# A change to a kernel

A Trainium2 kernel in raw Bass. Each change is traced through the code before it is run; then its result is given, and at the end why.

## The inputs

From the reference program:

~~~python
D_MODEL = 1024
BATCH = 1
SEQ = 256
DEPTH = 2
HEAD_DIM = 64
ATTN_SCALE = HEAD_DIM ** -0.5
ROPE_THETA = 10000.0
Q_BLOCK = 128
NEG_INF = -1e30
NORM_EPS = 1e-6
A_HEADS = D_MODEL // (4 * HEAD_DIM)
A_KV_HEADS = max(1, A_HEADS // 2)
A_WINDOW = 128
B_HEADS = D_MODEL // (4 * HEAD_DIM)
B_KV_HEADS = 1
CMP_STRIDE = 16
CMP_LEN = 2 * CMP_STRIDE
CMP_HIDDEN = 4 * HEAD_DIM
SLC_LEN = 64
SLC_TOPK = 16
NSA_WINDOW = 512
SLC_FORCED_SCORE = 1e9
C_HEAD_DIM = 128
C_HEADS = D_MODEL // (2 * C_HEAD_DIM)
CONV_WIDTH = 4
GDN_CHUNK = 64
D_FF_RAW = -(-8 * D_MODEL // 3)
D_FF = -(-D_FF_RAW // 256) * 256
A_Q = A_HEADS * HEAD_DIM
A_KV = A_KV_HEADS * HEAD_DIM
B_Q = B_HEADS * HEAD_DIM
B_KV = B_KV_HEADS * HEAD_DIM
B_GATES = 3 * B_HEADS
C_QK = C_HEADS * C_HEAD_DIM
MIX_WIDTH = A_Q + B_Q + C_QK
IN_SPLITS = (A_Q, A_KV, A_KV, B_Q, B_KV, B_KV, B_KV, B_KV, B_KV, B_KV, B_GATES, 3 * C_QK, C_QK, C_HEADS, C_HEADS)
IN_WIDTH = sum(IN_SPLITS)
N_HEADS = 16
A_HEADS_2 = 8
def setup_inputs(seed=0):
    out = dict(first_inputs(seed))
    for name, value in second_inputs(seed + 1).items():
        if name != "x":
            out[name + "_2"] = value
    return out
def setup_inputs(seed=0):
    import zlib
    import numpy as np
    out = dict(_drawn_inputs(seed))
    spreads = {}
    factors = {'attn_sinks': 5.828,
     'cmp_pe_k': 8.0,
     'cmp_pe_v': 3.861,
     'idx_k_norm_2': 3.211,
     'ffn_norm_2': 2.752,
     'conv_b_2': 2.769,
     'final_norm_2': 2.835}
    for name, (base, spread) in spreads.items():
        noise = np.random.default_rng([zlib.crc32(name.encode()), seed]).standard_normal(out[name].shape)
        drawn = base * np.exp(spread * noise) if base else spread * noise
        out[name] = jnp.asarray(drawn.astype(out[name].dtype))
    for name, factor in factors.items():
        out[name] = (out[name] * factor).astype(out[name].dtype)
    return out
~~~

## The kernel

This version passes the check below. Parts that the changes do not touch are left out, as marked.

~~~python
import concourse.bass as bass
from concourse import mybir
from contextlib import ExitStack
F32 = mybir.dt.float32
F32R = mybir.dt.float32r
ALU = mybir.AluOpType
ACT = mybir.ActivationFunctionType
AX = mybir.AxisListType
P = 128
S = 256
QT = S // P
D = 1024
KT = D // P
# ... lines 14 to 18 left out
CH = 512
HALF = KT * CH // 2
# ... lines 21 to 23 left out
ADA_FIRST = 2 * D // CH
SLOTS = 3
# ... lines 26 to 29 left out
N_CMP = S // 16 - 1
# ... lines 31 to 35 left out
NORM_AHEAD = 3
DEPTH = 3
LEVELS = 7
# ... lines 39 to 41 left out
MOD_COL = 256
# ... lines 43 to 65 left out
def hybrid_then_mixture(nc, xT, c, vec1, vec2, consts, dist, table, ada, w_mix, w_tok, w_cmp, w_out, w_gu, w_dn,
                        even_in, even_tail, odd_in, w_o2, w_up2, w_dn2, y, bias_dram,
                        bias_wide):
    phases = {}
    halves = []
    count = dict(chunk=0, event=0, tile=0)
    chunk_end = []
    ada_at = []
# ... lines 74 to 76 left out
        ph = phases[name] = dict(n0=count["chunk"], e0=count["event"], t0=count["tile"], u0=len(halves), chunks=len(kinds),
                                 at=[], kinds=kinds, tile_event=[])
        for j, kind in enumerate(kinds):
# ... lines 80 to 121 left out
    phase("down0", DOWN, FT * P // 2)
    phase("odd", ["columns", "tokens"] + ["columns"] * 3 + ["tokens"])
    phase("o1", OUT)
# ... lines 125 to 130 stand in the diff
    late = [u for l in range(L1) for u in range(phases[f"out{l}"]["u0"], phases[f"out{l}"]["u0"] + AHEAD)]
    norm_input = [None, "out0", "dn0", "out1", "dn1", None, "o0", "down0", "o1", "down1"]
    in_place = 4
# ... lines 134 to 142 left out
    with ctx:
# ... lines 144 to 148 left out
        ring = sb("ring", [P, SLOTS, KT * CH])
# ... lines 150 to 163 left out
        mod = sb("mod", [P, L1, 48])
        gain = sb("gain", [P, L1, 2, KT])
# ... lines 166 to 185 left out
        h_lo = split_part("h_lo", "h", 0, KT, S)
        mix_lo = split_part("mix_lo", "mix", 0, KT, S)
        hi_T = split_part("hi_T", "lg", 0, KT, S)
# ... lines 189 to 247 left out
        acc = view(18432, 2, CH)
# ... lines 249 to 263 left out
        bank = ctx.enter_context(nc.psum_tensor("bank", [P, 8, 512], F32))
# ... lines 265 to 268 left out
        def vec(l, name):
            at, n = V1[name]
            return v1[:, l, at:at + n]
# ... lines 272 to 284 left out
        first_in = sem("first_in")
        consts_in = sem("consts_in")
        half_in_first = sem("half_in_first")
        first_hi_ready = [sem(f"first_hi_ready{u}") for u in range(2)]
        first_lo_ready = [sem(f"first_lo_ready{u}") for u in range(2)]
# ... lines 290 to 292 left out
        slot_in = [sem(f"slot_in{s}") for s in range(SLOTS)]
        gemm_ready = sem("gemm_ready")
# ... lines 295 to 308 left out
        acc_ready = sem("acc_ready")
        rows_ready = sem("rows_ready")
        mod_ready = sem("mod_ready")
        late_in = [sem(f"late_in{half}") for half in range(2)]
        mod_read = sem("mod_read")
# ... lines 314 to 319 left out
        std_ready = sem("std_ready")
        hn_ready = sem("hn_ready")
        h_hi_ready = sem("h_hi_ready")
# ... lines 323 to 328 left out
        h_ready = sem("h_ready")
# ... lines 330 to 395 left out
        dve_chain = sem("dve_chain")
# ... lines 397 to 410 left out
        def hybrid_units(l):
# ... lines 412 to 422 left out
            def both(v):
# ... lines 424 to 445 left out
        def biased_units(q0, k0, v0, groups, bset, g0, sel, step=2):
# ... lines 447 to 478 left out
        def _(sp):
            sp.dma_start(c_in[:, :], c).then_inc(c_loaded, 16)
            def load(n, src, size):
                if n >= SLOTS:
                    kind, value = chunk_end[n - SLOTS]
                    sp.wait_ge(gemm_ready if kind == "event" else rows_ready, value)
                sp.dma_start(ring[:, n % SLOTS, 0:size], src).then_inc(slot_in[n % SLOTS], 16)
            def load_phase(name, src, per_chunk, size):
                ph = phases[name]
                n0, e0, chunks = ph["n0"], ph["e0"], ph["chunks"]
# ... lines 489 to 491 left out
                if turns > 1:
                    with sp.Fori(0, turns) as i:
                        for j in range(SLOTS):
                            sp.wait_ge(gemm_ready, i * (SLOTS * per_chunk) + e0 + per_chunk * (j + 1))
                            sp.dma_start(ring[:, (n0 + j) % SLOTS, 0:size].rearrange("p (a n) -> p a n", a=1),
                                         src[bass.ds(i * SLOTS + SLOTS + j, 1)].rearrange("a p n -> p a n"))\
                                .then_inc(slot_in[(n0 + j) % SLOTS], 16)
                    done = SLOTS * (turns + 1)
                else:
                    done = min(SLOTS, chunks)
                for j in range(done, chunks):
                    load(n0 + j, src[j], size)
            full = KT * CH
            def load_ada(m):
                load(ada_at[m], ada[m], full)
            for l in range(L1):
                if l == 0:
# ... lines 509 to 528 stand in the diff
                        for dst, src in ((cn[:, CN_FIRST:CNW], consts[:, CN_FIRST:CNW]),
                                         (v1[:, :, V1_FIRST:V1W], vec1[:, :, V1_FIRST:V1W])):
                            sp.dma_start(dst, src).then_inc(consts_in, 16)
                load(phases[f"tok{l}"]["n0"], w_tok[l], KT * TOKW)
                for j, at in enumerate(phases[f"in{l}"]["at"]):
                    size = KT * CMP_AT if j == 1 else full
                    load(at, w_mix[l][3 + j][:, 0:size], size)
# ... lines 536 to 539 left out
                if l == 0:
                    sp.dma_start(v2[:, :, :], vec2).then_inc(vec2_in, 16)
                    sp.wait_ge(tab_out, 16)
# ... lines 543 to 549 left out
            sp.wait_ge(wide_out, 16)
            sp.wait_ge(gemm_freed, phases["first"]["t0"])
            sp.dma_start(bias2[:, 0, :, :], skewed(0)).then_inc(bias_in, 16)
# ... lines 553 to 566 left out
        def _(pe):
            def chunk_in(n):
                pe.wait_ge(slot_in[n % SLOTS], 16 * (n // SLOTS + 1))
# ... lines 570 to 577 left out
            def split_half(u, cols):
                n, at, size, _ = halves[u]
                hi = hi_part(u, size).rearrange("p (k n) -> p k n", n=cols)
                lo = w_lo[:, n % SLOTS, at:at + size].rearrange("p (k n) -> p k n", n=cols)
                return hi, lo
            def half_in(u):
                pe.wait_ge(w_lo_ready, u + 1)
            def three(out, w_parts, x_parts, start, stop):
                (wh, wl), (xh, xl) = w_parts, x_parts
                nc.tensor.matmul(out, wh, xh, start=start, stop=False)
                nc.tensor.matmul(out, wh, xl, start=False, stop=False)
                return nc.tensor.matmul(out, wl, xh, start=False, stop=stop)
            def channel_tile(out, w, col, src, k0=0, ks=KT, width=P):
                (wh, wl), (xh, xl) = w, src
                for k in range(ks):
                    last = three(out, (wh[:, k, col:col + width], wl[:, k, col:col + width]),
                                 (xh[:, k0 + k, :], xl[:, k0 + k, :]), k0 + k == 0, k0 + k == KT - 1)
                return last
            def normalised(first):
                def wait(k):
                    pe.wait_ge(h_ready, first + k + 1)
                return wait
# ... lines 600 to 607 stand in the diff
                        last = three(bank[:, m, 0:S], (wh[:, k, cs], wl[:, k, cs]), (xh[:, k, :], xl[:, k, :]),
# ... lines 609 to 614 stand in the diff
                for k in range(ks):
                    last = three(out, (xh[:, k0 + k, qs], xl[:, k0 + k, qs]), (wh[:, k, lo:hi], wl[:, k, lo:hi]),
                                 k0 + k == 0, k0 + k == KT - 1)
                return last
# ... lines 619 to 628 stand in the diff
                        tile_free(name, 0)
                        first_tiles(w, src, ready)
                        continue
                    for m in range(cols // P):
# ... lines 633 to 644 stand in the diff
            def tokens_chunk(name, nn, j, first_bank=0, parts=(0, 1), between=None):
                for part in parts:
                    u = phases[name]["u0"] + 2 * nn + part
                    half_in(u)
                    w = split_half(u, CH // 2)
                    for qt in range(QT):
# ... lines 651 to 654 left out
                        if part == 1 or qt == QT - 1:
                            last.then_inc(gemm_ready, 1)
                        if between and qt == 0:
                            between()
            def norm_sums(n):
                for k in range(KT):
                    if n in added:
                        if 0 < k < KT - 2:
                            continue
                        if k == 0:
                            pe.wait_ge(sq_added, added.index(n) + 1)
# ... lines 666 to 672 left out
            def stream_on(count, src=cn[:, 0:CH]):
                for _ in range(count):
                    nc.tensor.matmul(bank[:, 6, :], const("ones"), src, start=True, stop=True)
            def ada_dots(m, to, i, count):
                chunk_in(ada_at[m])
                w = ring[:, ada_at[m] % SLOTS, :].rearrange("p (k n) -> p k n", k=KT)
                one_column = slice(COLS - 1 - i, 2 * COLS - 1 - i)
                for k in range(KT):
                    rows = slice(COLS * (k % 4), COLS * (k % 4) + COLS)
                    last = nc.tensor.matmul(bank[rows, to, :], c_wide[:, k, one_column], w[:, k, :],
# ... lines 683 to 693 stand in the diff
                pe.wait_ge(acc_ready, m + 1)
                for t in range(4):
                    rows = slice(COLS * t, COLS * t + COLS)
                    last = nc.tensor.matmul(bank[rows, to, 0:P], one_row[:, COLS - 1 - i:2 * COLS - 1 - i],
                                            late_sums[:, m % 2, t * P:t * P + P], start=i == 0, stop=i == count - 1,
                                            tile_position=(0, COLS * t))
                last.then_inc(mod_ready, 1)
            def turn_late(group):
                pe.wait_ge(late_copied, group + 1)
                nc.tensor.transpose(bank[:, 7, LATE_COL:LATE_COL + P], acc[:, 0, 0:P], ident).then_inc(late_turned, 1)
# ... lines 704 to 714 left out
                    last = nc.tensor.matmul(bank[:, U["bank"] + s // 2, (s % 2) * S:(s % 2) * S + U["w"]],
                                            U["q"][s], U["k"][s], start=True, stop=True)
# ... lines 717 to 728 left out
            def values(u):
                U = units[u]
                pe.wait_ge(pt_ready, u + 1)
                if U["start"] and evacs_before(u):
                    pe.wait_ge(o_evac, evacs_before(u))
                tiles = key_tiles(u)
                for heads in U["pv"]:
                    for kt, n in tiles:
                        for lo, hi, rows, col, v in heads:
                            last = nc.tensor.matmul(
                                bank[rows, 6, col * P:(col + hi - lo) * P], v(kt), pT[0:n, u % 2, kt, lo * P:hi * P],
                                start=U["start"] and kt == 0, stop=U["end"] and kt == tiles[-1][0])
                last.then_inc(pv_done, 1)
# ... lines 742 to 762 left out
            def log_decays(l):
# ... lines 764 to 766 left out
                for ch in range(NCH):
                    last = nc.tensor.matmul(bank[:, 4 + ch // 4, (ch % 4) * P:(ch % 4) * P + P], gB[:, ch, :], upper,
                                            start=True, stop=True)
# ... lines 770 to 776 stand in the diff
                    pe.wait_ge(consts_in, 16 * 2)
                token_major(l, 0)
                columns_chunk(conv_name, 2, 8, src, parts=(1,))
                for qt in range(QT):
                    tile_free(f"tok{l}", qt)
                for part in range(2):
                    u = phases[f"tok{l}"]["u0"] + part
                    half_in(u)
                    for qt in range(QT):
                        last = token_tile(bank[:, qt, 0:TOKW], split_half(u, TOKW), 0, TOKW, src, qt,
                                          KT // 2 * part, KT // 2)
                        if part == 1 or qt == QT - 1:
                            last.then_inc(gemm_ready, 1)
# ... lines 790 to 967 left out
            def out_half(l, half, k0, k1):
                ph = phases[f"out{l}"]
                half_in(ph["u0"] + half)
                wh, wl = split_half(ph["u0"] + half, CH // 2)
                for m in range(2):
                    cs = slice(m * P, m * P + P)
# ... lines 974 to 978 left out
            def unsplit_chunk(name, n):
                ph = phases[name]
                done = KT * wide.index(name) + min(wide.index(name) + 1, L1)
# ... lines 982 to 985 left out
                for k in range(KT):
                    pe.wait_ge(unscaled_ready, done + k + 1)
                    for t in (2, 3, 0, 1):
                        if k == 0 and t == 1:
                            pe.wait_ge(gemm_freed, ph["t0"])
                        cs = slice(t % 2 * P, t % 2 * P + P)
# ... lines 992 to 1028 left out
            def down(name, done):
                ph = phases[name]
                def part_sum(j, part):
                    u = ph["u0"] + (j + 2 * part if j < 2 else 2 * j + part)
                    half_in(u)
                    wh, wl = split_half(u, P)
                    both, right = bank[:, 4 + j % 3, :], bank[:, 4 + j % 3, S:2 * S]
# ... lines 1036 to 1043 left out
                    last.then_inc(gemm_ready, 1)
                def next_modulation(j):
                    if name == "dn0" and j in NEXT_ADA:
                        if j == NEXT_ADA[0]:
                            pe.wait_ge(mod_read, 2)
# ... lines 1049 to 1052 left out
                pe.wait_ge(hidden_ready, done - 5)
# ... lines 1054 to 1056 left out
                pe.wait_ge(hidden_ready, done)
# ... lines 1058 to 1065 left out
                        if name == "dn0" and j == KT - 1 and part == 0:
                            turn_late(1)
            pe.wait_ge(tables_in, 16 * 2)
            for a in range(2):
# ... lines 1070 to 1086 stand in the diff
                    pe.wait_ge(mod_read, 4)
                    norm_sums(n)
                    stream_on(4)
                pe.wait_ge(tab_copied, 2)
                m = ADA_L * l + ADA_FIRST
# ... lines 1092 to 1096 left out
            def woven_halves(t0, h0):
                def taken(tiles):
                    pe.wait_ge(gemm_freed, t0 + tiles)
                def columns_half(i, j):
                    half_in(h0 + i)
                    w = split_half(h0 + i, CH // 2)
                    for m in range(2):
                        taken(max(j + m - 2, 0))
                        channel_tile(bank[:, WOVEN[(j + m) % 3], 0:S], w, m * P, (hi_T, h_lo)).then_inc(gemm_ready, 1)
                def tokens_half(i, j, part):
                    half_in(h0 + i)
                    w = split_half(h0 + i, CH // 2)
                    for qt in range(QT):
# ... lines 1110 to 1113 left out
                        if part == 1 or qt == QT - 1:
                            last.then_inc(gemm_ready, 1)
                return taken, columns_half, tokens_half
            def out_part(l, half, k0, k1, tiles=(0, 1)):
                out = phases[f"o{l}"]
                half_in(out["u0"] + half)
                wh, wl = split_half(out["u0"] + half, CH // 2)
                for m in tiles:
# ... lines 1122 to 1124 left out
                    cs = slice(m * P, m * P + P)
# ... lines 1126 to 1178 left out
                nc.tensor.matmul(bank[:, 6, 0:S], const("halves"), tmp[:, 0, :], start=True, stop=True)\
# ... lines 1180 to 1330 left out
        def _(act):
            ch = Chain(act, act_chain)
            def norm_squares(n, scale=None, shift=None):
# ... lines 1334 to 1338 left out
                for j in range(4):
# ... lines 1340 to 1355 left out
                    if scale is not None:
                        if j == 0 and shift is not None:
                            nc.scalar.activation(unscaled[:, :, S], shift, ACT.Copy).then_inc(unscaled_ready, 1)
# ... lines 1359 to 1361 left out
                act.wait_ge(ssq_ready, own_gap.index(n) + 1)
                nc.scalar.activation(std[:, :], bank[:, 7, 0:S], ACT.Sqrt, bias=const("eps"), scale=1.0 / D)\
                    .then_inc(std_ready, 1)
                if scale is not None:
                    unscaled_tiles(3)
                elif ph:
# ... lines 1368 to 1375 stand in the diff
                    else:
                        ins = nc.scalar.activation(hi_T[:, k, :], h[:, k, :], ACT.Identity, bias=shift[:, k:k + 1])
                    ins.then_inc(h_hi_ready, 1)
            def high(u, turn=None, late_now=False):
                if u >= len(halves) or u in unsplit or ((u in late or u in own_home) and not late_now):
                    return
                n, at, size, _ = halves[u]
                slot, arrived = n % SLOTS, 16 * (n // SLOTS + 1)
                if at == 0:
                    act.wait_ge(slot_in[slot], arrived if turn is None else turn * 16 + arrived)
                if u in own_home:
                    act.wait_ge(scores_ready, stages[own_home[u]][0] + 4)
                elif u >= AHEAD:
                    used = halves[u - AHEAD * (2 if u - AHEAD in unsplit else 1)][3]
                    act.wait_ge(gemm_ready, used if turn is None else turn * (4 * SLOTS) + used)
                nc.scalar.activation(hi_part(u, size), ring[:, slot, at:at + size], ACT.Copy)\
# ... lines 1392 to 1411 stand in the diff
                nc.scalar.activation(dst, src, func).then_inc(gemm_freed, 1)
            def exps(u):
                U, b = units[u], units[u]["b"]
# ... lines 1415 to 1428 left out
            def take_conv(l, t):
                act.wait_ge(gemm_ready, phases[f"conv{l}"]["tile_event"][t])
                nc.scalar.activation(conv_in[:, t, 3:3 + S], bank[:, t % 4, 0:S], ACT.Copy)
                nc.scalar.activation(conv[:, t, :], bank[:, t % 4, 0:S], ACT.Copy,
                                     scale=vec(l, "conv")[:, 36 + t:37 + t]).then_inc(gemm_freed, 1)
            def four(ap):
                return ap.rearrange("p (a n) -> p a n", a=4)
            def rows_of(l, part):
                for cc in range(2):
# ... lines 1438 to 1446 left out
                    else:
                        for i in range(GH):
                            at = 160 + GH * cc + i
                            last = nc.scalar.activation(vb[:, GH * cc + i, :], bank[:, b, i * P:i * P + P], ACT.Copy,
                                                        scale=small[:, at:at + 1])
# ... lines 1452 to 1504 left out
            def mixing(l):
# ... lines 1506 to 1564 left out
                for cc in range(2):
# ... lines 1566 to 1572 left out
                    nc.scalar.activation(small[:, at], small[:, 144 + GH * cc:148 + GH * cc], ACT.Sqrt,
                                         bias=const("eps"), scale=1.0 / GD).then_inc(o_std, 1)
                    if cc == 0:
                        act.wait_ge(o_evac, evacs_before(stages[f"hybrid{l}"][1]))
                        nc.scalar.activation(hi_T[:, 2:4, :], mix[:, 2:4, :], ACT.Copy).then_inc(mix_hi_ready, 1)
# ... lines 1578 to 1586 left out
            def late_rows(m, at):
                act.wait_ge(mod_ready, m + 1)
                nc.scalar.activation(acc[:, 0, 0:P], bank[:, at, 0:P], ACT.Copy).then_inc(late_copied, 1)
# ... lines 1590 to 1595 left out
            nc.scalar.activation(c_silu[:, :], c_in[:, :], ACT.Silu).then_inc(c_ready, 1)
            act.wait_ge(tab_ready, 1)
            for a in range(2):
# ... lines 1599 to 1607 stand in the diff
                if l:
                    norm_squares(n)
                if l == 0:
# ... lines 1611 to 1617 stand in the diff
                input_columns(l)
                mixing(l)
                norm_squares(n + 1, gain[:, l, 1, :], mod[:, l, 24:32])
                norm_high(n + 1, mod[:, l, 24:32])
                ph = phases[f"gu{l}"]
                def gate_chunk(j, turn=None):
                    step = 0 if turn is None else turn * (4 * SLOTS)
# ... lines 1625 to 1628 left out
                    for b in range(2):
# ... lines 1630 to 1634 left out
                        act.wait_ge(gemm_ready, step + ph["e0"] + 4 * j + 2 * b + 1)
                        act.wait_ge(gemm_freed, step + ph["t0"] + 4 * j + 2 * b - 2)
                        nc.scalar.activation(sg[:, b, :], bank[:, 2 * b, 0:S], ACT.Silu).then_inc(sg_ready, 1)
                        high(ph["u0"] + 2 * j + b + AHEAD, turn)
                    act.wait_ge(gemm_freed, step + ph["t0"] + 4 * j + 4)
# ... lines 1640 to 1649 left out
            def squares_and_high(l, n):
                u0 = phases[late_norms[l]]["u0"]
                for k in range(KT):
# ... lines 1653 to 1660 left out
                    if l == 0:
                        nc.scalar.activation(late_squares[:, at, S:2 * S], x[:, k, :], ACT.Square,
                                             scale=const("final1")[:, k:k + 1])
# ... lines 1664 to 1799 left out
            for l, woven_layer in enumerate((even_layer, odd_layer)):
# ... lines 1801 to 1807 left out
                def value_chunk(j, turn=None):
                    step = 0 if turn is None else turn * (4 * SLOTS)
# ... lines 1810 to 1845 left out
        def _(dve):
            V = nc.vector
            ch = Chain(dve, dve_chain)
            def rms(n):
                dve.wait_ge(std_ready, own_gap.index(n) + 1)
                ch(V.reciprocal(rstd[:, :], std[:, :]))
            def normalise_tile(k, scale, out, sig):
                V.scalar_tensor_tensor(out=out[:, k, :], in0=x[:, k, :], scalar=scale[:, k:k + 1], in1=rstd[:, :],
                                       op0=ALU.mult, op1=ALU.mult).then_inc(sig, 1)
            def normalise_into(n, scale, out, sig):
                rms(n)
                for k in range(KT):
                    normalise_tile(k, scale, out, sig)
            def normalise(n, scale, shift=None):
# ... lines 1860 to 1874 stand in the diff
                    else:
                        ins = V.scalar_tensor_tensor(out=h_lo[:, k, :], in0=h[:, k, :], scalar=shift[:, k:k + 1],
                                                     in1=hi_T[:, k, :].bitcast(F32), op0=ALU.add, op1=ALU.subtract)
                    ins.then_inc(h_ready, 1)
                    if k + NORM_AHEAD < KT:
                        normalise_tile(k + NORM_AHEAD, scale, h, hn_ready)
                if norm_input[n] and not before:
                    low(phases[norm_input[n]]["u1"] - 1 + AHEAD)
            def low(u, turn=None, late_now=False):
# ... lines 1884 to 1888 left out
                V.tensor_tensor(w_lo[:, n % SLOTS, at], ring[:, n % SLOTS, at], hi_part(u, size).bitcast(F32),
                                ALU.subtract).then_inc(w_lo_ready, 3 if u + 1 in unsplit else 1)
            def scale_tiles(name):
                ph = phases[name]
                dve.wait_ge(gemm_ready, ph["e0"] + 4)
# ... lines 1894 to 1898 left out
            def first_low(u, piece):
                slot, at = halves[u][0] % SLOTS, piece * HALF // 2
                of = slice(u * HALF + at, u * HALF + at + HALF // 2)
                if piece:
                    dve.wait_ge(w_hi_ready, u + 1)
                else:
                    dve.wait_ge(first_hi_ready[u], 1)
                V.tensor_tensor(w_lo[:, slot, of], ring[:, slot, of], w_hi[:, u, at:at + HALF // 2].bitcast(F32), ALU.subtract)\
                    .then_inc(w_lo_ready if piece else first_lo_ready[u], 1)
# ... lines 1908 to 2014 left out
            def rope(l, t):
# ... lines 2016 to 2019 left out
                V.tensor_tensor(rot[:, t, :], tmp[:, 0, :], tmp[:, 1, :], ALU.add).then_inc(rope_done, 1)
# ... lines 2021 to 2032 left out
            def convolution(l, part):
                cw = vec(l, "conv").rearrange("p (j t) -> p j t", j=4)
                dve.wait_ge(gemm_freed, phases[f"conv{l}"]["t0"] + 4 * part + 4)
                for tap in range(3):
                    if tap:
                        ch.wait()
                    for t in range(4 * part, 4 * part + 4):
                        ins = V.scalar_tensor_tensor(out=conv[:, t, :], in0=conv_in[:, t, tap:tap + S],
                                                     scalar=cw[:, tap, t:t + 1], in1=conv[:, t, :],
                                                     op0=ALU.mult, op1=ALU.add)
# ... lines 2043 to 2045 left out
                            ch.mark(ins)
            def input_columns(l):
                u0 = phases[f"conv{l}"]["u0"]
# ... lines 2049 to 2057 stand in the diff
                convolution(l, 1)
                lows(7, 9)
                convolution(l, 2)
                lows(9, 10)
# ... lines 2062 to 2064 left out
                V.tensor_scalar(ga, ga, 1.0, None, ALU.add).then_inc(g_arg, 1)
# ... lines 2066 to 2083 left out
            def mixing(l):
# ... lines 2085 to 2116 left out
                def update(lv):
                    done = l * 2 * (LEVELS - 1) + 2 * (lv - 1)
# ... lines 2119 to 2177 left out
                for cc in range(2):
                    cs = slice(cc * P, cc * P + P)
# ... lines 2180 to 2229 left out
            def residual(name, gate, late=None):
# ... lines 2231 to 2235 left out
                for k in range(KT):
# ... lines 2237 to 2253 left out
                    if late:
                        l, n, gain = late
# ... lines 2256 to 2263 left out
                    if norm_input.index(name) in added and k in (4, 6):
                        dve.wait_ge(sq_ready, sq_before[norm_input.index(name)] + k // 2)
                        ch(V.tensor_tensor(h[:, 0:2, :], h[:, 0:2, :], h[:, k - 2:k, :], ALU.add))
                        if k == 6:
                            V.tensor_tensor(h[:, 0, :], h[:, 0, :], h[:, 1, :], ALU.add).then_inc(sq_added, 1)
# ... lines 2269 to 2282 left out
            def modulation(l, m0, m1):
                at = MOD_COL + 4 * ADA_L * l
                ch(V.tensor_tensor(mod[:, l, 4 * m0:4 * m1], bank[:, 7, at + 4 * m0:at + 4 * m1],
                                   vec(l, "ada_b")[:, 4 * m0:4 * m1], ALU.add))
# ... lines 2287 to 2291 left out
                ins = V.tensor_tensor(by_chunk(mod[:, l, 4 * m0:4 * m1]), turned, by_chunk(vec(l, "ada_b")[:, 4 * m0:4 * m1]), ALU.add)
# ... lines 2293 to 2295 left out
                else:
                    ch(ins)
            def norm_gain(l, part):
# ... lines 2299 to 2322 stand in the diff
                dve.wait_ge(w_lo_ready, phases[f"out{l}"]["u0"] + AHEAD)
                residual(f"out{l}", mod[:, l, 16:24])
                normalise(n + 1, gain[:, l, 1, :], mod[:, l, 24:32])
                ph = phases[f"gu{l}"]
                def gate_chunk(j, turn=None):
                    step = 0 if turn is None else turn * (4 * SLOTS)
# ... lines 2329 to 2333 left out
                    for b in range(2):
                        dve.wait_ge(sg_ready, tiles + FT * l + 2 * j + b + 1)
                        if first:
                            dve.wait_ge(tile_scaled, 4 * l + 2 * b + 2)
                            V.scalar_tensor_tensor(out=act_T[:, b, :], in0=bank[:, WIDE_BANK + 2 * b + 1, 0:S],
                                                   scalar=shift_sums[:, 2 * b + 1:2 * b + 2], in1=sg[:, b, :],
                                                   op0=ALU.add, op1=ALU.mult).then_inc(gemm_freed, 2)
                            continue
                        dve.wait_ge(gemm_ready, step + ph["e0"] + 4 * j + 2 * b + 2)
# ... lines 2343 to 2506 left out
            for l, woven_layer in enumerate((even_layer, odd_layer)):
# ... lines 2508 to 2513 left out
                def value_chunk(j, turn=None):
                    step = 0 if turn is None else turn * (4 * SLOTS)
# ... lines 2516 to 2523 left out
                    for b in range(2):
                        dve.wait_ge(cv_ready, tiles + FT * l + 2 * j + b + 1)
                        for tap in (1, 0):
                            shift = 2 - tap
# ... lines 2528 to 2557 left out
        def _(pool):
# ... lines 2559 to 2576 left out
            def weigh(m, half, m_next):
                k0 = KT // 2 * half
# ... lines 2579 to 2637 left out
def shape_constants():
# ... lines 2639 to 2660 left out
    end = np.arange(N_CMP)[None, :] * 16 + 31
# ... lines 2662 to 2678 left out
def kernel(**inputs):
# ... lines 2680 to 2698 left out
    w_mix, w_tok, vec1 = [], [], []
    for l in range(L1):
# ... lines 2701 to 2704 left out
        three = np.concatenate([pack(first[:, CH:CH + CH // 2]), pack(first[:, CH + CH // 2:]), np.zeros((P, KT * P), np.float32)], axis=1)
# ... lines 2706 to 2723 left out
    parts.update(final1=cols(a["final_norm"]), final2=cols(a["final_norm_2"]),
                 knorm=np.concatenate([knorm, knorm])[:, None])
# ... lines 2726 to 2760 left out
~~~

## The check

Each version is built for the chip and then run in the instruction-level simulator with its race detector on. The run must end, and the outputs must be finite and agree with the reference within bounds. A version can fail by a data race, a semaphore race, a deadlock, NaN or inf, wrong values, a read of memory that it has not written, or a refusal by the build. The simulator fills memory that was never written with NaN and refuses most reads of bytes that still belong to an earlier tile. The race detector takes semaphore waits and drains, with what follows from them, as order. Queue order serves between TensorE's matmuls and transposes, except in the row-tile case below; on another engine it does not order a compute instruction's write after an earlier compute instruction's read, whatever the distance. It also counts as data races, when nothing orders them, two engines on one PSUM bank and 32-partition quadrant, reads included; two matmuls from different row tiles of one tiling mode into one bank and quadrant; and two Pool instructions in which different Q7 cores both read or both write the same 16 partitions, the cores being counted from each operand's start partition. A wait on an engine's compute instruction covers its earlier compute instructions. Most reads of SBUF or PSUM bytes last written under another tensor's name are refused, padding included.

## Change 1, to the kernel above

~~~diff
--- before.py
+++ after.py
@@ -125,6 +125,16 @@
     phase("up1", UP)
     phase("down1", DOWN, FT * P // 2)
     ada_at.extend([None] * 2)
+    def place(n):
+        return {0: 0, 2: 1, ADA_FIRST: 2, 1: 3, 3: 4}.get(n, n + 1)
+    listed, chunk_end = chunk_end, [None] * (len(chunk_end) + 1)
+    for n, end in enumerate(listed):
+        chunk_end[place(n)] = end
+    chunk_end[place(2)], chunk_end[place(1)], chunk_end[ADA_FIRST + 1] = listed[1], listed[2], listed[ADA_FIRST]
+    halves = [(place(n), *rest) for n, *rest in halves]
+    for ph in phases.values():
+        ph["n0"], ph["at"] = place(ph["n0"]), [place(n) for n in ph["at"]]
+    ada_at = [n if n is None else place(n) for n in ada_at]
     ada_alone = [m for m in range(ADA) if ada_at[m] is None]
     on_pe = [m for m in range(ADA) if ada_at[m] is not None]
     own_home = {phases[f"o{l}"]["u0"] + AHEAD: f"{name}" for l, name in enumerate(("even", "odd"))}
@@ -509,20 +519,22 @@
                     for dst, src in ((dist_sb[:, :, :], dist), (table_sb[:, :], table)):
                         sp.dma_start(dst, src).then_inc(tables_in, 16)
                     load_ada(0)
-                    load_ada(1)
+                    load_ada(2)
                     for dst, src in ((x[:, :, :], xT), (cn[:, 0:CN_FIRST], consts[:, 0:CN_FIRST]),
                                      (v1[:, :, 0:V1_FIRST], vec1[:, :, 0:V1_FIRST])):
                         sp.dma_start(dst, src).then_inc(first_in, 16)
-                    for m in range(2, ADA_FIRST):
-                        load_ada(m)
+                    at = phases["conv0"]["at"][0]
+                    both = ring[:, at % SLOTS, :].rearrange("p (a k n) -> p a k n", a=2, k=KT)
+                    both_from = w_mix[0][0].rearrange("p (a k n) -> p a k n", a=2, k=KT)
+                    sp.dma_start(both[:, :, 0:KT // 2, :], both_from[:, :, 0:KT // 2, :]).then_inc(half_in_first, 16)
+                    load_ada(1)
+                    load_ada(3)
+                    for part in range(2):
+                        sp.dma_start(both[:, part, KT // 2:KT, :], both_from[:, part, KT // 2:KT, :])\
+                            .then_inc(slot_in[at % SLOTS], 16)
                 m = ADA_L * l + ADA_FIRST
                 for j, at in enumerate(phases[f"conv{l}"]["at"]):
                     if l == j == 0:
-                        kind, value = chunk_end[at - SLOTS]
-                        sp.wait_ge(rows_ready, value)
-                        sp.dma_start(ring[:, at % SLOTS, 0:HALF], w_mix[0][0][:, 0:HALF]).then_inc(half_in_first, 16)
-                        sp.dma_start(ring[:, at % SLOTS, HALF:2 * HALF], w_mix[0][0][:, HALF:2 * HALF])\
-                            .then_inc(slot_in[at % SLOTS], 16)
                         continue
                     load(at, w_mix[l][j], full)
                     if l == 0 and j == 1:
@@ -600,8 +612,6 @@
             def first_tiles(w, src, ready):
                 (wh, wl), (xh, xl) = w, src
                 for k in range(KT):
-                    if k == KT // 2:
-                        half_in(0)
                     ready(k)
                     for m in range(2):
                         cs = slice(m * P, m * P + P)
@@ -609,6 +619,37 @@
                                      k == 0, k == KT - 1)
                         if k == KT - 1:
                             last.then_inc(gemm_ready, 1)
+            def opening_tiles(src, ready):
+                w = [split_half(u, CH // 2) for u in range(2)]
+                xh, xl = src
+                def part(t, k):
+                    wh, wl = w[t // 2]
+                    cs = slice(t % 2 * P, t % 2 * P + P)
+                    last = three(bank[:, t, 0:S], (wh[:, k, cs], wl[:, k, cs]), (xh[:, k, :], xl[:, k, :]), k == 0, k == KT - 1)
+                    if k == KT - 1:
+                        last.then_inc(gemm_ready, 1)
+                pe.wait_ge(first_lo_ready[0], 1)
+                for k in range(KT // 2):
+                    ready(k)
+                    for t in range(2):
+                        part(t, k)
+                ada_dots(1, 5, 0, 2)
+                ada_dots(3, 5, 1, 2)
+                pe.wait_ge(first_lo_ready[1], 1)
+                for t in (2, 3):
+                    for k in range(KT // 2):
+                        part(t, k)
+                    if t == 2:
+                        columns_of(1, 2, 2, 4)
+                half_in(0)
+                for k in range(KT // 2, KT):
+                    ready(k)
+                    for t in range(2):
+                        part(t, k)
+                half_in(1)
+                for t in (2, 3):
+                    for k in range(KT // 2, KT):
+                        part(t, k)
             def token_tile(out, w, lo, hi, src, qt, k0=0, ks=KT):
                 (wh, wl), (xh, xl) = w, src
                 qs = slice(qt * P, qt * P + P)
@@ -619,10 +660,7 @@
             def columns_chunk(name, nn, j, src, ready=None, first_bank=0, parts=(0, 1), between=None):
                 for part in parts:
                     u = phases[name]["u0"] + 2 * nn + part
-                    if u < 2:
-                        pe.wait_ge(first_lo_ready[u], 1)
-                    else:
-                        half_in(u)
+                    half_in(u)
                     cols = halves[u][2] // KT
                     w = split_half(u, cols)
                     if ready and j + part == 0:
@@ -633,12 +671,6 @@
                         t = j + 2 * part + m
                         tile_free(name, t)
                         out = bank[:, (first_bank + t) % 4, 0:S]
-                        if u == 1 and m == 0:
-                            channel_tile(out, w, m * P, src, 0, KT // 2)
-                            half_in(u)
-                            rest = [part_w[:, KT // 2:KT, :] for part_w in w]
-                            channel_tile(out, rest, m * P, src, KT // 2, KT // 2).then_inc(gemm_ready, 1)
-                            continue
                         channel_tile(out, w, m * P, src).then_inc(gemm_ready, 1)
                         if between and m == 0:
                             between()
@@ -683,11 +715,11 @@
                                             start=i == 0 and k < 4, stop=i == count - 1 and k >= 4,
                                             tile_position=(0, COLS * (k % 4)))
                 last.then_inc(rows_ready, 2)
-            def columns_of(m0, count):
-                pe.wait_ge(acc_ready, m0 + count)
+            def columns_of(m0, count, step=1, done=None):
+                pe.wait_ge(acc_ready, done or m0 + count)
                 at = MOD_COL + 4 * m0
                 for t in range(4):
-                    last = nc.tensor.matmul(bank[:, 7, at + t:at + 4 * count:4], acc[:, 0, t * P:t * P + P],
+                    last = nc.tensor.matmul(bank[:, 7, at + t:at + 4 * step * count:4 * step], acc[:, 0, t * P:t * P + P],
                                             const("pick")[:, 0:count], start=True, stop=True)
                 last.then_inc(mod_ready, count)
             def late_row(m, to, i, count):
@@ -770,7 +802,10 @@
                 last.then_inc(gc_ready, 1)
             def input_columns(l, ready):
                 conv_name, name, src = f"conv{l}", f"in{l}", (hi_T, h_lo)
-                columns_chunk(conv_name, 0, 0, src, ready)
+                if l == 0:
+                    opening_tiles(src, ready)
+                else:
+                    columns_chunk(conv_name, 0, 0, src, ready)
                 columns_chunk(conv_name, 1, 4, src)
                 columns_chunk(conv_name, 2, 8, src, parts=(0,))
                 if l == 0:
@@ -1070,17 +1105,12 @@
                 last = nc.tensor.matmul(bank[0:16, a, 0:BIAS_W], table_sb[:, :], dist_sb[:, a, :], start=True, stop=True)
             last.then_inc(tab_ready, 1)
             pe.wait_ge(c_ready, 1)
-            ada_dots(0, 2, 0, ADA_FIRST)
-            ada_dots(1, 2, 1, ADA_FIRST)
+            ada_dots(0, 4, 0, 2)
+            ada_dots(2, 4, 1, 2)
             pe.wait_ge(first_in, 16 * 3)
+            columns_of(0, 2, 2, 2)
             norm_sums(0)
-            ada_dots(2, 2, 2, ADA_FIRST)
-            pe.wait_ge(std_ready, 1)
-            stream_on(4, x[:, 0:2, :])
-            ada_dots(3, 2, 3, ADA_FIRST)
-            stream_on(2, x[:, 0:2, :])
-            columns_of(0, ADA_FIRST)
-            stream_on(4, x[:, 0:2, :])
+            stream_on(8, x[:, 0:2, :])
             n = 0
             for l in range(L1):
                 if l:
@@ -1368,8 +1398,11 @@
                     high(ahead[-1])
             def norm_high(n, shift=None):
                 for k in range(KT):
-                    if n == 0 and k in (NORM_AHEAD, NORM_AHEAD + 2):
-                        first_high(1, k // (NORM_AHEAD + 1))
+                    if n == 0 and k == KT // 2:
+                        ada_rows(2, 2, 5)
+                        first_high(0, 1)
+                    if n == 0 and k == KT // 2 + 2:
+                        first_high(1, 1)
                     act.wait_ge(hn_ready, KT * split_norms.index(n) + k + 1)
                     if shift is None:
                         ins = nc.scalar.activation(hi_T[:, k, :], h[:, k, :], ACT.Copy)
@@ -1392,20 +1425,20 @@
                     .then_inc(w_hi_ready, 3 if u + 1 in unsplit else 1)
             def first_high(u, piece):
                 slot = halves[u][0] % SLOTS
-                if u == 0:
+                if piece:
+                    act.wait_ge(slot_in[slot], 16 * 2)
+                else:
                     act.wait_ge(half_in_first, 16)
-                else:
-                    act.wait_ge(slot_in[slot], 16 * (halves[u][0] // SLOTS + 1))
                 at = piece * HALF // 2
                 nc.scalar.activation(w_hi[:, u, at:at + HALF // 2], ring[:, slot, u * HALF + at:u * HALF + at + HALF // 2], ACT.Copy)\
                     .then_inc(w_hi_ready if piece else first_hi_ready[u], 1)
             def late_high(l, u0, u1):
                 for u in range(u0, u1):
                     high(phases[f"out{l}"]["u0"] + u, late_now=True)
-            def ada_rows(m0, count, at):
-                act.wait_ge(rows_ready, 2 * on_pe.index(m0) + 2 * count)
-                if m0:
-                    act.wait_ge(mod_ready, m0)
+            def ada_rows(before, count, at):
+                act.wait_ge(rows_ready, 2 * (sum(n < before for n in on_pe) + count))
+                if before:
+                    act.wait_ge(mod_ready, before)
                 nc.scalar.activation(acc[:, 0, :], bank[:, at, :], ACT.Copy).then_inc(acc_ready, count)
             def take(name, j, dst, src, func=ACT.Copy):
                 act.wait_ge(gemm_ready, phases[name]["tile_event"][j])
@@ -1599,9 +1632,9 @@
                 nc.scalar.activation(tab_rows[:, a, :], bank[0:16, a, 0:BIAS_W], ACT.Copy).then_inc(tab_copied, 1)
             act.wait_ge(tab_copied, 2)
             act.dma_start(bias_dram.rearrange("a h d -> h a d"), tab_rows[:, :, :]).then_inc(tab_out, 16)
+            ada_rows(0, 2, 4)
             act.wait_ge(first_in, 16 * 3)
             norm_squares(0)
-            ada_rows(0, ADA_FIRST, 2)
             n = 0
             for l in range(L1):
                 m = ADA_L * l + ADA_FIRST
@@ -1611,7 +1644,7 @@
                     act.wait_ge(tab_out, 16)
                 if l == 0:
                     first_high(0, 0)
-                    first_high(0, 1)
+                    first_high(1, 0)
                 norm_high(n, mod[:, l, 0:8])
                 if l == 0:
                     high(2)
@@ -1860,15 +1893,10 @@
                 before = norm_input[n] in ("out0", "out1", "o0", "o1")
                 if before:
                     low(phases[norm_input[n]]["u1"] - 1 + AHEAD)
-                if n:
-                    rms(n)
+                rms(n)
                 for k in range(NORM_AHEAD):
                     normalise_tile(k, scale, h, hn_ready)
-                if n == 0:
-                    first_low(0, 0)
                 for k in range(KT):
-                    if n == 0 and k == 2:
-                        first_low(0, 1)
                     dve.wait_ge(h_hi_ready, KT * split_norms.index(n) + k + 1)
                     if shift is None:
                         ins = V.tensor_tensor(h_lo[:, k, :], h[:, k, :], hi_T[:, k, :].bitcast(F32), ALU.subtract)
@@ -2049,9 +2077,6 @@
                 def lows(i0, i1):
                     for i in range(i0, i1):
                         low(u0 + i)
-                if l == 0:
-                    first_low(1, 0)
-                    first_low(1, 1)
                 lows(AHEAD if l else 2, 5)
                 convolution(l, 0)
                 lows(5, 7)
@@ -2299,24 +2324,55 @@
                 return V.scalar_tensor_tensor(out=gain[:, l, part, :], in0=mod[:, l, 24 * part + 8:24 * part + 16],
                                               scalar=1.0, in1=vec(l, ("norm_mix", "norm_ffn")[part]),
                                               op0=ALU.add, op1=ALU.mult)
+            def half_modulation(part):
+                def of_part(ap):
+                    return ap.rearrange("p (a n) -> p a n", a=2)[:, :, 4 * part:4 * part + 4]
+                dve.wait_ge(mod_ready, 2 * part + 2)
+                ch(V.tensor_tensor(of_part(mod[:, 0, 0:16]), of_part(bank[:, 7, MOD_COL:MOD_COL + 16]),
+                                   of_part(vec(0, "ada_b")[:, 0:16]), ALU.add))
+                at = slice(4 * part, 4 * part + 4)
+                return V.scalar_tensor_tensor(out=gain[:, 0, 0, at], in0=mod[:, 0, 8 + 4 * part:12 + 4 * part], scalar=1.0,
+                                              in1=vec(0, "norm_mix")[:, at], op0=ALU.add, op1=ALU.mult)
+            def first_normalise(scale, shift):
+                def low_tiles(k0):
+                    for k in (k0, k0 + 1):
+                        dve.wait_ge(h_hi_ready, k + 1)
+                        V.scalar_tensor_tensor(out=h_lo[:, k, :], in0=h[:, k, :], scalar=shift[:, k:k + 1],
+                                               in1=hi_T[:, k, :].bitcast(F32), op0=ALU.add, op1=ALU.subtract).then_inc(h_ready, 1)
+                def two_tiles(k0):
+                    for k in (k0, k0 + 1):
+                        normalise_tile(k, scale, h, hn_ready)
+                dve.wait_ge(first_in, 16 * 3)
+                ch(half_modulation(0))
+                rms(0)
+                two_tiles(0)
+                first_low(0, 0)
+                low_tiles(0)
+                two_tiles(2)
+                low_tiles(2)
+                first_low(1, 0)
+                half_modulation(1).then_inc(mod_read, 1)
+                dve.wait_ge(mod_read, 1)
+                two_tiles(4)
+                first_low(0, 1)
+                low_tiles(4)
+                two_tiles(6)
+                first_low(1, 1)
+                low_tiles(6)
             V.memset(c_wide[:, :, :], 0.0).then_inc(c_zeroed, 1)
             ch(V.memset(one_row[:, :], 0.0))
             ch(V.memset(one_row[:, COLS - 1:COLS], 1.0))
             V.memset(conv_in[:, :, 0:3], 0.0).then_inc(act_ready, 1)
             dve.wait_ge(act_ready, 1)
             dve.wait_ge(c_ready, 1)
-            rms(0)
             n = 0
             for l in range(L1):
                 if l:
                     ch(V.memset(conv_in[:, :, 0:3], 0.0))
                 if l == 0:
-                    dve.wait_ge(first_in, 16 * 3)
-                    dve.wait_ge(mod_ready, ADA_FIRST)
-                    modulation(0, 0, ADA_FIRST)
-                    norm_gain(0, 0).then_inc(mod_read, 1)
-                    dve.wait_ge(mod_read, 1)
-                normalise(n, gain[:, l, 0, :], mod[:, l, 0:8])
+                    first_normalise(gain[:, 0, 0, :], mod[:, 0, 0:8])
+                else:
+                    normalise(n, gain[:, l, 0, :], mod[:, l, 0:8])
                 m = ADA_L * l + ADA_FIRST
                 input_columns(l)
                 mixing(l)
~~~

### Trace

1. Hunks in order.
 - Phase setup: `place` renumbers chunks, and `chunk_end`, `halves`, `n0`, `at` and `ada_at` follow it.
 - SP: load order becomes ada 0, ada 2, inputs, first k-half of conv chunk 0, ada 1, ada 3, then two second k-halves.
 - PE: `first_tiles` loses `half_in(0)`; `opening_tiles` is new (banks 0-3, 5, 7); `columns_chunk` is simplified; `columns_of` gains `step` and `done`; the prologue moves ada dots to bank 4.
 - ACT: `norm_high`, `first_high` and `ada_rows` change, and so does the order around `norm_squares(0)`.
 - DVE: `half_modulation` and `first_normalise` are new; `rms(0)` and two `first_low` groups move.

2. Slots. ADA_FIRST = 2*1024/512 = 4. Old numbers: ada 0..3 are chunks 0..3, and conv0's first chunk is presumably 4. `place` gives 0→0, 2→1, 4→2, 1→3, 3→4, and n≥5→n+1. Slots: ada0 in 0, ada2 in 1, conv0 in 2, ada1 in 0, ada3 in 1. Number 5 (slot 2) is a phantom, the second arrival of conv0. Slot 2 therefore gets `half_in_first` 16 for the first halves and two `slot_in[2]` increments of 16 for the second halves, total 32. Chunk 6 (slot 0) is old 5, and chunk 8 (slot 2) waits for 16*(8//3+1)=48. Prior 32 plus 16 is 48, consistent.

3. Do slots of later phases survive the +1? All n≥5 shift alike, so Fori loops with `(n0 + j) % SLOTS` stay consistent. `ph["n0"]` for an empty phase would also shift. Users outside those printed, such as a saved `count["chunk"]`, are not visible.

4. `chunk_end`. Length is old+1. `listed[n]` goes to place(n), then overrides follow: `chunk_end[place(2)]=chunk_end[1]=listed[1]`, `chunk_end[3]=listed[2]`, `chunk_end[5]=listed[4]`. rows_ready increments by 2 per chunk on PE: ada0→2, ada2→4, ada1→6, ada3→8. listed[0]=2, listed[1]=4, listed[2]=6, listed[3]=8 on the old pattern. chunk_end[0]=2, [1]=4, [3]=6, [4]=listed[3]=8. Chunk 6 waits on chunk_end[3]=6, which is ada1 done; chunk 7 on 8, ada3; chunk 8 on chunk_end[5]=listed[4], conv chunk 0's gemm event. Chunk 3 (ada1, slot 0) waits rows_ready 2, and chunk 4 waits 4. All match. `load(n)` for n=0,1 has no wait.

5. Later ada chunks: does the rows count remain right? `ada_rows` in the old form waited 2*on_pe.index(m0)+2*count. The new form is 2*(count of on_pe below `before` + count): (0,2,4) gives 4, and (2,2,5) gives 2*(2+2)=8. A later caller with m0 in on_pe gets the same index. `act.wait_ge(mod_ready, before)`: for before=2 it waits mod_ready≥2, the first `columns_of`, which has read acc. That protects `acc` against overwrite.

6. PE prologue. `ada_dots(0,4,0,2)` does chunk_in(0), slot_in[0]≥16. `ada_dots(2,4,1,2)` does chunk_in(1), slot_in[1]≥16. Start flag is i==0 and k<4, stop is i==1 and k≥4, so bank 4 closes after two. i=0 puts row 0 of each 32-row quadrant, i=1 row 1. The row tiles: tile_position (0, 32*j) all share row 0, so queue order suffices. `columns_chunk(conv0,1,4)` uses `(first_bank+t)%4`, banks 0-3, so bank 4 is not reused near. `take_conv` reads banks t%4 as well.

7. `columns_of(0,2,2,2)`: waits acc_ready≥2. at=MOD_COL=256, and the columns are 256+t : 256+t+16 : 8. Stop = at+t.. written as `at + 4*step*count` = 272; with start 256+t and step 8 it gives 256+t and 264+t, count 2. These are chunk 0 (cols 0-3) and chunk 2 (cols 8-11). `pick[:,0:2]` picks row 0 and row 1, so ada0→0..3 and ada2→8..11. Pick's source is `cn`; the wait `first_in 48` precedes. Is acc produced before? ACT `ada_rows(0,2,4)` waits rows_ready 4, copies bank 4 and increments acc_ready by 2. mod_ready becomes 2.

8. Deadlock check with ACT: `ada_rows(0,2,4)` needs PE dots 0 and 2, which need c_ready, issued earlier by ACT, and the `c_wide` build. Loads ada0 and ada2 have no SP waits. Closed.

9. Bank 7 now: `norm_sums(0)` writes bank[:,7,0:S] after columns_of at 256.. . Both have start=True; columns_of's matmul flag start clears bits of bank 7. The first columns_of precedes norm_sums, complete groups. The second, `columns_of(1,2,2,4)`, runs after norm_sums finished. No open group in bank 7. Columns 260+t and 268+t, up to 275 by slice stop 276: chunks 1 and 3. Correct.

10. Does a second engine touch bank 7 meanwhile? DVE `half_modulation(0)` reads `bank[:,7,256:272]` part 0 columns after mod_ready≥2. PE `norm_sums(0)` writes bank 7 columns 0:S after `columns_of(0,...)`, on the same quadrants. `half_modulation(0)` waits `mod_ready` 2 and `first_in` 48 only. Are they ordered? `first_normalise` runs `ch(half_modulation(0))` first and only then `rms(0)`, which holds `dve.wait_ge(std_ready, 1)`. So the bank 7 read on DVE is preceded by nothing that follows norm_sums(0).

11. Can PE be held back? `norm_sums(0)` waits for squares from ACT's `norm_squares(0)`; its left-out lines may add more. ACT's `norm_squares(0)` waits `first_in`, not a DVE signal in the printed lines. The old code had `modulation` reading after `mod_ready` 4, with columns_of after `norm_sums(0)` and std_ready 1, so bank 7 was quiet. In the new order, PE's matmuls to bank 7 and DVE's read of bank 7 are unordered both ways.

12. Could ACT read bank 7 too? `activation(std, bank[:,7,0:S], Sqrt)` follows `ssq_ready`, with no DVE wait printed; it is a second access unordered against the DVE read. The conflict rule counts one bank and quadrant, reads included, whatever the columns. Might the DVE precede by a wait chain? The only possible one would be norm_squares(0) waiting on DVE after this read; `mod_read` is first incremented in `half_modulation(1)`, `hn_ready` after rms. `ch` marks dve_chain, which PE or ACT does not wait on in printed lines. `norm_squares` lines 1334-1355 are left out, but the code before did not have this DVE instruction, and the diff adds no wait there.

13. Could the read always come after norm_sums? It needs a wait such as the one on std_ready, absent before it. DVE's earlier waits are its own `dve_chain`, `act_ready`, `c_ready`, `first_in`, `mod_ready`. None follows norm_sums. The race stands.

14. Second half: `half_modulation(1)` waits mod_ready≥4, after PE's second `columns_of`. PE's next use of bank 7 comes later, past `opening_tiles`. `columns_of(1...)` writing bank 7 versus ACT's std read: PE's `ready(0)` waits h_ready, which follows std. Against DVE read (0): h_ready follows it. Ordered.

15. Circular wait? ACT at k=4: `ada_rows(2,2,5)` needs rows 8, PE `ada_dots(3,...)` after h_ready 4, which needs h_hi 4, hn 4: DVE `two_tiles(2)`. Present. PE then waits first_lo_ready[1], from DVE after ACT `first_high(1,0)`, earlier. PE's `columns_of(1,2,2,4)` after tile 2 needs acc_ready 4 from ACT. ACT's `first_high(0,1)` waits slot_in[2]≥32; SP has no wait beyond rows 4. `half_in(0)` needs DVE `first_low(0,1)`, after hn 6. No cycle.

16. The two `slot_in[2]` DMAs share a semaphore; the wait for the full 32 covers both. `first_high(u,0)` reads k 0-3 of each half: offset u*HALF, size HALF/2, matching the `[a k n]` split. Values are sound, and `gain` halves index correctly.

17. Forecast: the outstanding fault is DVE's read of bank 7 in `half_modulation(0)`, unordered with PE's `norm_sums(0)` and ACT's square-root read of the same bank and quadrants. The Trainium skill's PSUM page states that two engines on one bank and quadrant collide even at disjoint columns. It arises before any output is compared, so a data race is expected first.

Verdict before the run: it fails with a data race (chance of passing: 12 in 100).

### Result

The version failed with a data race.

~~~text
PsumBankConflict: PSUM bank conflict (core 0): DVE READ(bank) and the earlier PE WRITE(bank) both use PSUM bank 7, partitions 0-31, and nothing orders them: the earlier instruction is PE instruction #24 and engine DVE is only synchronized with PE instructions through #22.
Prior Instruction I-508 :  PE Matmult out=[dt.float32@bank_set+3584:[[4096, 128], [1, 256]]] in=[dt.float32@h_set+256:[[2048, 128], [1, 256]], dt.float32@cn_set:[[2334, 128], [1, 128]]] start_tensor_calc=False stop_tensor_calc=False tile_size=(128, 128) tile_position=(0, 0) 
Current Instruction I-13932 : DVE TensorTensor wait:S[mod_ready]>=2 out=[dt.float32@mod_set:[[96, 128], [8, 2], [1, 4]]] in=[dt.float32@bank_set+3840:[[4096, 128], [8, 2], [1, 4]], dt.float32@v1_set+16:[[1336, 128], [8, 2], [1, 4]]] op=AluOpType.add  update:S[dve_chain]++1
~~~

## Trying a fix

Step 10 found it: the DVE TensorTensor waiting on mod_ready>=2 is half_modulation(0), and PE #24, beyond #22, is a norm_sums(0) matmul into bank 7. This repair orders that read after the sums and step 12's ACT read; std_ready, awaited in rms(0), supplies both.

~~~diff
--- before.py
+++ after.py
@@ -2344,6 +2344,6 @@
                         normalise_tile(k, scale, h, hn_ready)
                 dve.wait_ge(first_in, 16 * 3)
+                rms(0)
                 ch(half_modulation(0))
-                rms(0)
                 two_tiles(0)
                 first_low(0, 0)
~~~

With rms(0) first, DVE waits for the ACT square root, which itself follows the PE sums, so bank 7 is quiet until columns_of(1, 2, 2, 4), and that follows h_ready. No cycle arises: `half_modulation(0)` raises only `dve_chain`, which PE and ACT do not wait on, and DVE already waited for `std_ready` right after it. No count changes, and both chained results still precede two_tiles(0). The risk left is a hidden second fault, likely in the reuse of acc or in left-out lines. Chance of passing: 83 in 100.

The patched version passed the check.

The run confirms that the awaited `std_ready` closes the conflict, with no second fault showing; the patched version was not run on a chip. This cures the fault. It gives up the overlap of the first half modulation with the norm sums, and makes it wait for the reciprocal too. Another place to mend is PE: wait for `std_ready` before `columns_of(0, 2, 2, 2)`, placed after `norm_sums(0)`; that placement was not run. The conflict with ACT's read was not reported separately.

## Why change 1 failed

The rule comes from the check's description and the Trainium skill's PSUM page: two engines on one bank and quadrant collide even at disjoint columns. A wait on `mod_ready` covers PE only through the last matmul of `columns_of`, not the sums issued after it. In the kernel before the change, PE waited for `std_ready` before `columns_of(0, ADA_FIRST)`, so the `mod_ready` count that DVE awaited already stood behind both the sums and ACT's read; `rms(0)` came first on DVE as well.

A chip could be harmed too: if the accesses overlap, `PSUM_COLLISION`, status 1004 and wrong read data follow (not run).

The trace in hindsight. Steps 10 to 13 decided it. Step 9 is false in "up to 275 by slice stop 276": the start is 260+t with step 8, so the largest column is 271. Step 2's old number for conv0 ("presumably 4") and step 14's next bank 7 use rested on left-out lines, as did the norm square waits in step 12; the result settles the last for the PE pair. The conflict with ACT's `Sqrt` read, named in step 12, is closed in the patched version because DVE's read now follows `std_ready`, which that ACT instruction raises. The pass supports the closing of the slot, `chunk_end` and deadlock doubts.

To carry over. When a reordering lets one engine read a PSUM bank earlier, check every access by another engine to the same bank and quadrants, at any column and reads included: each must be ordered before or after the moved read. The producing engine's instructions past the awaited increment are among them. Also list the waits that the moved read used to sit behind.
